# A change to a kernel

A Trainium2 kernel in Tile. Each change is traced through the code before it is run; then its result is given, and at the end why.

## The inputs

From the reference program:

~~~python
D_MODEL = 2048
BATCH = 1
SEQ = 512
DEPTH = 1
MEM_LEN = 256
EPS = 1e-6
NEG = -1e30
BIG = 1e30
NSA_HEADS = 8
NSA_KV_HEADS = 2
NSA_GROUP = NSA_HEADS // NSA_KV_HEADS
NSA_DK = 128
NSA_DV = 128
CMP_LEN = 32
CMP_STRIDE = 16
CMP_HIDDEN = 256
SEL_BLOCK = 64
SEL_TOP = 16
WINDOW = 512
NSA_QBLOCK = 64
GLA_HEADS = 4
GLA_DK = 128
GLA_DV = 256
GLA_GATE_RANK = 16
GLA_GATE_NORM = 16.0
GLA_CHUNK = 64
D_MIX = NSA_HEADS * NSA_DV + GLA_HEADS * GLA_DV
MEM_HEADS = 4
MEM_DH = 128
D_FF = -(-8 * D_MODEL // (3 * 256)) * 256
IN_SIZES = (
    NSA_HEADS * NSA_DK,
    NSA_KV_HEADS * NSA_DK, NSA_KV_HEADS * NSA_DV,
    NSA_KV_HEADS * NSA_DK, NSA_KV_HEADS * NSA_DV,
    NSA_KV_HEADS * NSA_DK, NSA_KV_HEADS * NSA_DV,
    3 * NSA_HEADS,
    GLA_HEADS * GLA_DK, GLA_HEADS * GLA_DK,
    GLA_HEADS * GLA_DV,
    GLA_GATE_RANK,
    GLA_HEADS * GLA_DV,
)
D_IN = sum(IN_SIZES)
kernel_name = 'hymba_nsa_gla_alibi_memory_block'
~~~

The reference program's inputs, by name, type and shape:

~~~text
x: float32 [1, 512, 2048]
mem: float32 [1, 256, 2048]
g_mix: float32 [1, 2048]
w_in: float32 [1, 2048, 5672]
b_nsa_gate: float32 [1, 24]
g_q: float32 [1, 128]
g_kc: float32 [1, 128]
g_ks: float32 [1, 128]
g_kw: float32 [1, 128]
pe_k: float32 [1, 32, 128]
pe_v: float32 [1, 32, 128]
w_ck1: float32 [1, 4096, 256]
w_ck2: float32 [1, 256, 128]
w_cv1: float32 [1, 4096, 256]
w_cv2: float32 [1, 256, 128]
g_nsa_out: float32 [1, 128]
w_gk2: float32 [1, 16, 512]
b_gk: float32 [1, 512]
g_gla_out: float32 [1, 256]
w_out: float32 [1, 2048, 2048]
g_cross: float32 [1, 2048]
g_mem: float32 [1, 2048]
w_cq: float32 [1, 2048, 512]
w_ck: float32 [1, 2048, 512]
w_cv: float32 [1, 2048, 512]
g_cq: float32 [1, 128]
g_ck: float32 [1, 128]
w_co: float32 [1, 512, 2048]
g_ffn: float32 [1, 2048]
w_gu: float32 [1, 2048, 11264]
w_down: float32 [1, 5632, 2048]
~~~

## The kernel

This version passes the check below. Parts that the changes do not touch are left out, as marked.

~~~python
import math
from contextlib import ExitStack
import numpy as np
import concourse.bass as bass
import concourse.tile as tile
from concourse import mybir
from concourse._compat import with_exitstack
F32 = mybir.dt.float32
F32R = mybir.dt.float32r
U32 = mybir.dt.uint32
AF = mybir.ActivationFunctionType
OP = mybir.AluOpType
AX = mybir.AxisListType
T = 512
D = 2048
KT = D // 128
MEM = 256
NT = T // 128
D_FF = 5632
NF = D_FF // 128
KP = KT // 2
NB = D_FF // 512
AHEAD = 150
EVICT = 170
NK = NF // 2
NH = 8
GH = 4
GATE_NORM = 16.0
# ... lines 29 to 35 stand in the diff
IN_ORDER = (1, 2, 8, 3, 9, 4, 10, 5, 11, 6, 12, 7, 13)
TOFF = (0, 512, 896, 1152)
W_SUM, W_NORM, W_LEVEL = 3, 2, 2
FIRST_SUM, LAST_SUM = 70, 576
WARM = 18
X_AT = ("KV", (7, 9, 13, 12, 14, 0, 8, 3, 2, 11)), ("KS", (15, 4, 5, 6)), ("q1", (1,)), ("on", (10,))
OC = "M", "M", "on", "KV"
SV = {}
_n = 0
for _name, _w in (("g_mix", 16), ("g_cross", 16), ("g_mem", 16), ("g_ffn", 16), ("g_q", 1), ("g_kc", 1),
                  ("g_ks", 1), ("g_kw", 1), ("g_nsa", 1), ("g_gla", 2), ("b_gk", 4), ("g_cq", 1), ("g_ck", 1),
                  ("b_gate", 24), ("pe_k", 32), ("pe_v", 32), ("eps", 1), ("one", 1), ("valid", 4)):
    SV[_name] = (_n, _n + _w)
    _n += _w
NSV = _n
@with_exitstack
def hybrid_block(ctx: ExitStack, tc: tile.TileContext, x_t, mem_t, sv, cmat, umask, w_a, w_r67, w_v, w_vg, w_v3,
                 w_vsw, w_gk2, w_c1, w_c2, w_out, w_cq, w_ck, w_cv, w_co, w_gu, w_down, y_t):
    nc = tc.nc
    V, S, G, PE = nc.vector, nc.scalar, nc.gpsimd, nc.tensor
    const = ctx.enter_context(tc.tile_pool(name="const", bufs=1))
    held = ExitStack()
    pool_b = held.enter_context(tc.tile_pool(name="sbb", bufs=1))
    first = ExitStack()
    pool = first.enter_context(tc.tile_pool(name="sba", bufs=1, side="right"))
    LATE = {"X", "P", "PH", "PL", "Q", "n", "e", "st", "ss", "sm", "mn", "cf"}
    dram = ctx.enter_context(tc.tile_pool(name="dram", bufs=8, space=bass.MemoryType.DRAM))
    psp = ctx.enter_context(tc.tile_pool(name="ps", bufs=1, space=bass.MemoryType.PSUM))
    def sb(shape, tag, bufs, dt=F32):
        return (pool_b if tag in LATE else pool).tile(shape, dt, name=tag, tag=tag, bufs=bufs)
    def small(tag, bufs):
        return sb([128, 32], tag, bufs)
    def triple(tag):
        return small(tag, 2)[:, :3 * NT].rearrange("p (a i) -> p a i", i=NT)
    for tag, n, bufs in (("wh", 1024, 3), ("wl", 1024, 3), ("w", 1024, 4), ("KS", 544, 4)):
        sb([128, n], tag, bufs, F32R if tag in ("wh", "wl") else F32)
    ones_r = pool.tile([128, 128], F32R, name="ones_r")
    for tag, bufs in (("KV", 12), ("on", 3), ("q1", 2), ("rs", 1)):
        sb([128, 512], tag, bufs)
    cm = pool.tile([128, 640], F32, name="cm")
    vc = pool.tile([96, 256], F32R, name="vc")
    sb([128, NT, 32], "pc", 1)
    sb([128, 512], "M", 4)
    sb([128, NT, 3, 32], "pc3", 1)
    def bank(tag):
        return psp.tile([128, 512], F32, name=tag, tag=tag, bufs={"mm": 3, "s": 2, "t": 2, "o": 1}[tag])
    BUFS = {"X": 32, "KV": 12, "M": 4, "Q": 4, "st": 6, "e": 2, "q1": 2, "n": 3, "on": 3, "rs": 1, "ss": 1}
    def row(tag, dt=F32):
        return sb([128, 512], tag, BUFS[tag], dt)
    last_mm = [None]
    def mm(*args, **kw):
        last_mm[0] = PE.matmul(*args, **kw)
    class Flows:
        def __init__(self):
            self.now, self.live, self.marks = 0, [], []
        def start(self, gen):
            f = [0, gen]
            self.live.append(f)
            self.step(f)
# ... lines 95 to 99 left out
        def tick(self):
# ... lines 101 to 103 left out
            for f in list(self.live):
                if f[0] <= self.now:
                    self.step(f)
        def until(self, ready):
            while not ready():
                self.tick()
        def drain(self):
            self.until(lambda: not self.live)
    flows = Flows()
    td = [dram.tile([128, 2048], F32, name="td", tag="td", bufs=NK) for kp in range(NK)]
    def add_quarters(j, accumulate):
        dst = [td[i % NK][:, 1024 * (i // NK):1024 * (i // NK) + 1024] for i in (j, j - NK)]
        def go():
            if accumulate:
                i = G.dma_start(dst[0], dst[1] if j >= NK else w_down[1, j], accum_op=OP.add, max_dma_last_dim=2048)
# ... lines 119 to 125 left out
    def add_block(kp, k):
        d = gu0[kp]
        def go():
            if k == 0:
                i = G.dma_start(d, w_gu[0, kp])
            else:
                dst, src = ((d[:, 512:1536], w_gu[0, kp, :, 1024:2048]), (d[:, 1536:2048], d[:, 512:1024]),
                            (d[:, 0:512], d[:, 1536:2048]))[k - 1]
                i = G.dma_start(dst, src, accum_op=OP.add, max_dma_last_dim=2048)
# ... lines 135 to 141 left out
    for n, (_, go) in enumerate(turns):
        flows.marks.append((FIRST_SUM + n * (LAST_SUM - FIRST_SUM) // len(turns), go))
# ... lines 144 to 149 left out
    def split(hi, lo, src, gain=None):
        if gain is None:
            last_split[:] = S.copy(hi, src), V.tensor_sub(lo, src, hi)
        else:
            S.activation(hi, src, AF.Copy, scale=gain)
            V.scalar_tensor_tensor(lo, src, gain, hi, op0=OP.mult, op1=OP.subtract)
    def split_row(src, gain=None, tag="X"):
        pair = row(tag, F32R), row(tag, F32R)
        split(*pair, src, gain)
        return pair
    class Weights:
        def __init__(self, src, cols, cut=1024, ahead=400, raws=(), step=1024):
            self.src, self.cols, self.cut, self.step, self.raws, self.parts = src, cols, cut, step, raws, []
            self.fetched = {}
            if ahead:
                with tc.high_priority(offset=ahead):
# ... lines 166 to 171 left out
        def fetch(self, p, i=None):
            a, cs = self.pieces(p)
            if p not in self.fetched:
                self.fetched[p] = sb([128, 1280], *self.raws[p]) if self.raws else sb([128, 1024], "w", 4)
            for c in cs if i is None else cs[i:i + 1]:
                nc.sync.dma_start(self.fetched[p][:, c], self.src[:, a + c.start:a + c.stop])
        def load(self):
            p = len(self.parts)
            if p not in self.fetched:
                self.fetch(p)
            raw = self.fetched.pop(p)
            hi, lo = sb([128, 1024], "wh", 3, F32R), sb([128, 1024], "wl", 3, F32R)
            for c in self.pieces(p)[1]:
                split(hi[:, c], lo[:, c], raw[:, c])
            self.parts.append((hi, lo))
        def __call__(self, a, n):
            if a // self.cut == len(self.parts):
                self.load()
            hi, lo = self.parts[a // self.cut]
            c = a % self.cut
            return hi[:, c:c + n], lo[:, c:c + n]
    def mm3(ps, lhs, rhs, start, stop, again=False):
        mm(ps, lhs[0], rhs[0], start=start, stop=False, skip_group_check=again)
        mm(ps, lhs[0], rhs[1], start=False, stop=False, skip_group_check=again)
# ... lines 196 to 201 stand in the diff
    gates = pool.tile([128, NT, 24], F32, name="gates")
    fold = pool.tile([128, 64], F32, name="fold")
    S.dma_start(vecs, sv)
    S.preload_act_table_set("natural_log_exp_and_others")
    dist, cdist = cm[:, 0:512], cm[:, 512:640]
    def vec(name, i=0, p=slice(0, 128)):
        a = SV[name][0] + i
        return vecs[p, a:a + 1]
    eps, one = vec("eps"), vec("one")
    ones = pool.tile([128, 64], F32, name="ones")
    G.memset(ones, 1.0)
    warm = bank("s")
    for i in range(WARM):
        mm(warm[:64, :64], ones, ones, start=True, stop=True)
    for a in (0, 64):
        S.copy(ones_r[:, a:a + 64], ones)
    gains = held_vecs[:, NSV:NSV + 2]
    V.tensor_scalar(gains[:, 0:1], vec("g_q"), -HEAD_SCALE, None, op0=OP.mult)
    V.tensor_scalar(gains[:, 1:2], vec("g_cq"), HEAD_SCALE, None, op0=OP.mult)
    g_q, g_cq = gains[:, 0:1], gains[:, 1:2]
    def inv_rms(dst, src, n, tmp):
        S.activation(dst, src, AF.Ln, bias=eps, scale=1.0 / n)
        S.activation(dst, dst, AF.Exp, scale=-0.5)
        S.activation(tmp, dst, AF.Square)
        V.scalar_tensor_tensor(tmp, src, n * EPS, tmp, op0=OP.add, op1=OP.mult)
        V.tensor_scalar(tmp, tmp, -0.5 / n, 1.5, op0=OP.mult, op1=OP.add)
        V.tensor_mul(dst, dst, tmp)
    def column_sums(sq, cols=T, tag="n", ps="s", wait=1):
        hi, lo = row(tag, F32R)[:, :cols], row(tag, F32R)[:, :cols]
        split(hi, lo, sq)
        yield wait
        ps = bank(ps)[:, :cols]
        mm(ps, ones_r, hi, start=True, stop=False)
        mm(ps, ones_r, lo, start=False, stop=True)
        return ps
    def token_norm(ss, n, cols=T):
        rs = row("rs")[:, :cols]
        ps = yield from column_sums(ss, cols)
        inv_rms(rs, ps, n, row("n")[:, :cols])
        return rs
    def token_norm_col(ss, n, tiles, more=None):
        ps = bank("s")
        for i in range(tiles):
            mm(ps[:, i:i + 1], ss[:, 128 * i:128 * i + 128], one, start=True, stop=more is None)
            if more is not None:
                mm(ps[:, i:i + 1], more[:, 128 * i:128 * i + 128], one, start=False, stop=True)
        rc = const.tile([128, 8], F32, name="rc", tag="rc", bufs=4)[:, :tiles]
        inv_rms(rc, ps[:, :tiles], n, const.tile([128, 32], F32, name="rt", tag="rt", bufs=1)[:, :tiles])
        return rc
    def head_norm(ps, rs, gain, dst, cols=T):
        q1 = row("q1")[:, :cols]
        if len(rs.shape) == 3:
            V.tensor_mul(q1.rearrange("p (a n) -> p a n", a=2), ps.rearrange("p (a n) -> p a n", a=2), rs)
        else:
            V.tensor_mul(q1, ps, rs)
        sq = row("n")[:, :cols]
        S.activation(sq, q1, AF.Square)
        pn = yield from column_sums(sq, cols, wait=W_SUM)
        r, t = row("n")[:, :cols], row("n")[:, :cols]
        inv_rms(r, pn, 128, t)
        if isinstance(dst, tuple):
            V.scalar_tensor_tensor(t, q1, gain, r, op0=OP.mult, op1=OP.mult)
            split(*dst, t)
        else:
            V.scalar_tensor_tensor(dst, q1, gain, r, op0=OP.mult, op1=OP.mult)
    def wide(dt=F32):
        return sb([128, 544], "KS", 4, dt)
    def project(w, src, cols=T, m=128):
        ps = bank("mm")
        for kt in range(len(src)):
            mm3(ps[:m, :cols], w(m * kt, m), src[kt], start=kt == 0, stop=kt == len(src) - 1)
            if kt % (2 * T // cols) == 1:
                flows.tick()
        return ps[:m, :cols]
    def natural(src, lhs, cols, n, before=None, after=None, tags=("mm", "mm", "o", "mm"), each=1):
        banks_ = [bank(tags[i]) for i in range(n // each)]
        acc = [banks_[i // each][:, cols * (i % each):cols * (i % each) + 512 // each] for i in range(n)]
        for kq in range(4):
            if before:
                before(kq)
            w = Weights(src[kq], 4 * cols, 1024 // cols * cols)
            for k in range(4):
                kt = 4 * kq + k
                for i in range(n):
                    mm3(acc[i][:, :cols], lhs(kt, i), w(cols * k, cols), start=kt == 0 and i % each == 0,
                        stop=kt == KT - 1 and i % each == each - 1)
                    if i % 2:
                        flows.tick()
            if after:
                after(kq)
        return acc
    def natural_end(acc, a, b, r, dst):
        out = []
        for i, t in enumerate(acc):
            d = dst(i)
            out.append(d)
            if isinstance(d, tuple):
                split(*d, t[:, a:b], r[:, i:i + 1])
            else:
                S.activation(d, t[:, a:b], AF.Copy, scale=r[:, i:i + 1])
        return out
# ... lines 303 to 310 left out
    def load_mem(kt):
# ... lines 312 to 315 left out
        pair = row("X", F32R), row("X", F32R)
        for k in range(2):
            p = part(pair, MEM * k, MEM)
            split(*p, t[:, MEM * k:MEM * k + MEM], vec("g_mem", kt + k))
            mg.append(p)
        squares.append(t)
# ... lines 322 to 335 left out
    def mem_lhs(kt, i):
        if kt == len(mg):
            load_mem(kt)
        return part(mg[kt], 128 * i, 128)
# ... lines 340 to 348 left out
    def mem_norm():
        s = mem["ss"][:, :MEM]
        V.tensor_add(s, s, mem["ss"][:, MEM:])
        yield 6
        mem["col"] = token_norm_col(s, D, 2)
    def mem_values(acc):
        while "col" not in mem:
            yield 1
        for i, t in enumerate(natural_end(acc, 0, 512, mem["col"], lambda i: row("Q"))):
            memkv["v", i] = spill(t)
    def mem_keys(acc):
        while "col" not in mem:
            yield 1
        r = mem["col"]
        kn = sb([128, 64], "kn", 1)
        ssq, sc, tmp = [kn[:, 8 * i:8 * i + 8] for i in range(3)]
        for i in range(2):
            sq = row("n")
            S.activation(sq, acc[i], AF.Square, scale=r[:, i:i + 1])
            V.reduce_sum(ssq[:, 4 * i:4 * i + 4], sq.rearrange("p (h d) -> p h d", d=128), axis=AX.X)
        inv_rms(sc, ssq, 128, tmp)
        rows = []
        for i in range(2):
            V.tensor_scalar(sc[:, 4 * i:4 * i + 4], sc[:, 4 * i:4 * i + 4], r[:, i:i + 1], None, op0=OP.mult)
            t = row("Q")
            V.tensor_mul(t.rearrange("p (h d) -> p h d", d=128), acc[i].rearrange("p (h d) -> p h d", d=128),
                         sc[:, 4 * i:4 * i + 4, None].to_broadcast([128, 4, 128]))
            rows.append(t)
        yield 8
        for a in range(2):
            tp = bank("t")
            for h in range(2):
                for i in range(2):
                    c = MEM * h + 128 * i
                    PE.transpose(tp[:, c:c + 128], rows[i][:, 256 * a + 128 * h:256 * a + 128 * h + 128], ident)
            ck = row("Q")
            S.activation(ck, tp, AF.Copy, scale=vec("g_ck"))
            memkv["k", a] = spill(ck)
            yield 1
    acc_v = [bank("mm"), bank("o")]
    acc_k = [bank("t"), bank("t")]
    for kq in range(4):
        if kq:
            with tc.high_priority(offset=40):
# ... lines 393 to 396 left out
        else:
            wv = Weights(w_cv[kq], 2048, ahead=0, raws=(("P", 2), ("P", 2)), step=1024 if kq else 512)
            wk = Weights(w_ck[kq], 2048, ahead=0, raws=(("PH", PTB), ("PL", PTB)), step=1024 if kq else 512)
        if kq:
            with tc.high_priority(offset=20):
# ... lines 402 to 404 left out
        if kq == 3:
            flows.start(mem_norm())
# ... lines 407 to 411 left out
        for k in range(4):
# ... lines 413 to 415 left out
            flows.tick()
            for i in range(2):
                mm3(acc_k[i], mem_lhs(kt, i), wk(512 * k, 512), start=kt == 0, stop=kt == KT - 1)
            flows.tick()
    flows.start(mem_values(acc_v))
    flows.start(mem_keys(acc_k))
    nc.sync.dma_start(ident, cmat[:, 0:128])
    nc.sync.dma_start(cm, cmat[:, 128:768])
    xg = []
    ss = row("ss")
    def load_x(kt):
        xr = row("st")
        with tc.high_priority(offset=100):
            nc.sync.dma_start(xr, x_t[:, kt, :])
        xg.append(split_row(xr, vec("g_mix", kt)))
# ... lines 431 to 436 left out
    def x_ahead(kq):
        while len(xg) < min(4 * kq + 4, KT):
            load_x(len(xg))
        if kq == 3:
            flows.start(x_norm())
    def x_lhs(kt, i):
        return part(xg[kt], 128 * i, 128)
    norm = {}
    def x_norm():
        yield 8
        norm["row"] = yield from token_norm(ss, D)
        norm["col"] = token_norm_col(ss, D, NT)
    acc = natural(w_v, x_lhs, 512, NT, x_ahead)
    acc_3 = natural(w_v3, x_lhs, 256, NT, tags=("t", "t"), each=2)
    flows.until(lambda: "col" in norm)
# ... lines 452 to 462 stand in the diff
    def gate_logits(acc):
        S.copy(gk2, gkr)
        V.tensor_sub(gk2[64:96], gkr[64:96], gk2[64:96])
        al = row("q1").rearrange("p (i n) -> p i n", i=NT)
        G.memset(al, 0.0)
        a = SV["b_gate"][0]
        for i in range(NT):
            r = rc[:, i:i + 1]
            for c in range(0, 96, 32):
                V.tensor_scalar(al[:, i, c:c + 16], acc[i][:, :16], r, None, op0=OP.mult)
            V.scalar_tensor_tensor(gates[:, i], acc[i][:, 16:40], r, vecs[:, a:a + 24], op0=OP.mult, op1=OP.add)
        yield 2
        S.activation(gates, gates, AF.Exp, scale=-1.0)
        V.tensor_scalar(gates, gates, 1.0, None, op0=OP.add)
        V.reciprocal(gates, gates)
        gcmp = gates.rearrange("p i (h b) -> p i h b", b=3)[:, :, :, 0]
        va = SV["valid"][0]
        V.tensor_mul(gcmp, gcmp, vecs[:, va:va + NT][:, :, None].to_broadcast([128, NT, NH]))
        yield 2
        pg = bank("t")
        for i in range(NT):
            PE.transpose(pg[:96, 128 * i:128 * i + 128], al[:, i, :96], ident)
# ... lines 485 to 495 stand in the diff
    glas = []
    def gla_head(h, qk):
        c, u = row("KV"), row("KV")
        while "ga" not in norm:
            yield 1
        pz = bank("s")
        mm(pz, gk2[:, 128 * h:128 * h + 128], ga, start=True, stop=True)
        b = vec("b_gk", h)
        t1 = row("n")
        S.activation(t1, pz, AF.Abs, bias=b)
        S.activation(t1, t1, AF.Exp, scale=-1.0)
        S.activation(t1, t1, AF.Ln, bias=one)
        la = row("q1")
# ... lines 509 to 520 stand in the diff
        at = sb([128, 1280], "P", 2)
# ... lines 522 to 575 stand in the diff
                mm(ps[:, 0:256], qk[:, 0:128], qk[:, 256:512], start=True, stop=True)
                mm(ps[:, 256:512], qk[:, 128:256], qk[:, 256:512], start=True, stop=True)
                V.tensor_copy(at[:, 640:1152], ps)
            elif s == 128:
                mm(ps[:, 0:128], qk[:, 0:128], qk[:, 128:256], start=True, stop=True)
                mm(ps[:, 128:256], qk[:, 256:384], qk[:, 384:512], start=True, stop=True)
# ... lines 582 to 591 stand in the diff
            ready = prepare(s)
            yield W_LEVEL
            if before:
                products(*before)
            before = s, ready
        yield W_LEVEL
        products(*before)
        yield W_LEVEL
        off = (512, 896, 1152)
        os = []
        for m in range(2):
            o = bank("t" if m else "o")
            col = 256 * (h % 2) + 128 * m
            for j in range(NT):
                v = vl[h // 2][j][:, col:col + 128]
                mm(o[:, 128 * j:128 * j + 128], v, at[:, 128 * j:128 * j + 128], start=j == 0, stop=j in (0, 3))
                if j < 3:
                    n = 128 * (3 - j)
                    mm(o[:, 128 * j + 128:512], v, at[:, off[j]:off[j] + n], start=j == 0, stop=False)
            os.append(o)
            yield 1
        sq, s1 = row("on"), row("on")
        S.activation(sq, os[0], AF.Square)
        S.activation(s1, os[1], AF.Square)
        V.tensor_add(sq, sq, s1)
        pn = yield from column_sums(sq, T, "on", "s", W_SUM)
        r = row("on")
# ... lines 619 to 634 stand in the diff
        a = SV[pe][0] + 8 * lu
        p8 = vecs[:, a:a + 8][:, :, None].to_broadcast([128, 8, 31])
        l0, n0 = 8 * (lu % 2), lu // 2
        for kv in range(2):
            src = us[kv].rearrange("p (n l) -> p l n", l=16)
            V.tensor_add(blk[:, :, 32 * kv:32 * kv + 31], src[:, l0:l0 + 8, n0:n0 + 31], p8)
        halves = []
        for a in range(0, 8, 4):
            t = row("Q", F32R)
            t4 = t.rearrange("p (l r n) -> p l r n", r=2, n=64)
            split(t4[:, :, 0], t4[:, :, 1], blk[:, a:a + 4])
            halves.append(t)
        return halves
    def compress_unit(acc, which, lu, halves):
        w = Weights(w_c1[which, lu], 2048)
        for l in range(8):
            c = 128 * (l % 4)
            hi, lo = w(256 * l, 256)
            both = (acc[:, :256], halves[l // 4][:, c:c + 128], hi)
            high = (acc[:64, :256], halves[l // 4][:, c:c + 64], lo)
            first, last = lu == 0 and l == 0, lu == 3 and l == 7
            for i, m in enumerate((both, high) if first else (high, both)):
                mm(*m, start=first and i == 0, stop=last and i == 1)
            if l % 4 == 3:
                flows.tick()
    def compress_end(acc):
        a = row("q1")[:, :256]
        S.copy(a, acc[:, :256])
        yield 1
        pre = acc[:64, 256:]
        mm(pre, fold, a, start=True, stop=True)
        h1 = row("q1")[:64, :256]
        S.activation(h1, pre, AF.Exp, scale=-1.0)
        V.tensor_scalar(h1, h1, 1.0, None, op0=OP.add)
        V.reciprocal(h1, h1)
        V.tensor_mul(h1, pre, h1)
        yield 2
# ... lines 672 to 674 left out
        ht = sb([128, 2, 64], "ht", 1)
        V.tensor_copy(ht, pt[:, :128].rearrange("p (m n) -> p m n", n=64))
        yield 1
        return ht
    def short_rows(n):
        us = []
        for kv in range(2):
            ps = in_tile(n + kv)
            u = row("KV")
            V.tensor_mul(u, ps, rs)
            us.append(u)
# ... lines 686 to 690 left out
    def finish(gen, name):
        yield from gen
        done.add(name)
    def compressed_keys(acc):
        ht = yield from compress_end(acc)
        pk = bank("t")
        for m in range(2):
            mm(pk[:, :64], c2[:, 0, m, :], ht[:, m, :], start=m == 0, stop=m == 1)
        sk = sb([128, 64], "sk", 1)
        S.activation(sk, pk[:, :64], AF.Square)
        pn = yield from column_sums(sk, 64)
        rk = sb([128, 64], "rk", 1)
        inv_rms(rk, pn[:, :64], 128, sk)
        V.scalar_tensor_tensor(sk, pk[:, :64], vec("g_kc"), rk, op0=OP.mult, op1=OP.mult)
        for kv in range(2):
            split(*part(keys[0][kv], 0, 32), sk[:, 32 * kv:32 * kv + 32])
    def compressed_values(acc):
        ht = yield from compress_end(acc)
        h3 = row("q1")[:, :384].rearrange("p (m n) -> p m n", m=2)
        for m in range(2):
            V.tensor_copy(h3[:, m].rearrange("p (k r n) -> p k r n", k=2, r=3),
                          ht[:, m].rearrange("p (k n) -> p k n", k=2)[:, :, None, :].to_broadcast([128, 2, 3, 32]))
        yield 1
        pv = bank("t")
        for kv in range(2):
            for m in range(2):
                mm(pv[:96, 128 * kv:128 * kv + 128], h3[:, m, 96 * kv:96 * kv + 96], c2[:, 1, m, :],
                   start=m == 0, stop=m == 1)
        S.copy(vc, pv[:96, :256])
        V.tensor_sub(vc[32:64], pv[32:64, :256], vc[32:64])
    us = short_rows(8)
    acc = bank("t")
    for b in range(2):
        for kv in range(2):
            pair = compress_blocks(us, "pe_k", 2 * b + kv)
            ps = in_tile(12 + 2 * b + kv)
            keys[b][kv] = (row("KV", F32R), row("KV", F32R)) if b else (wide(F32R), wide(F32R))
            flows.start(finish(head_norm(ps, rs, vec(("g_ks", "g_kw")[b]), part(keys[b][kv], 0 if b else 32, T)),
                               ("k", b, kv)))
            compress_unit(acc, 0, 2 * b + kv, pair)
    flows.start(finish(compressed_keys(acc), "kc"))
    def nsa_head(h, ps):
        kv = h // 4
        slope = 2.0 ** -(h + 1)
        qn = row("Q", F32R), row("Q", F32R)
# ... lines 736 to 738 left out
        yield W_SUM
        pn = bank("s")
        for i in range(NT):
            mm(pn[:, i:i + 1], sq[:, 128 * i:128 * i + 128], one, start=True, stop=True)
# ... lines 743 to 746 left out
        V.tensor_mul(sc, sc, rc)
        V.reciprocal(sl, sc)
        V.tensor_scalar(sl, sl, slope, None, op0=OP.mult)
        V.tensor_scalar(neg, sc, -1.0, None, op0=OP.mult)
        yield W_NORM
        while not {"kc", ("k", 0, kv), ("k", 1, kv)} <= done or h and ("s", h - 1) not in done:
            yield 1
# ... lines 754 to 759 left out
        pc, pc3 = sb([128, NT, 32], "pc", 1), sb([128, NT, 3, 32], "pc3", 1)
        def visible(i, s):
            V.scalar_tensor_tensor(pc[:, i], cdist[:, 32 * i:32 * i + 32], sl[:, i:i + 1], s, op0=OP.mult, op1=OP.add)
        def weigh_blocks():
            V.tensor_reduce(mn[:, 0, :], pc, axis=AX.X, op=OP.min)
            V.tensor_sub(pc, mn[:, 0, :][:, :, None].to_broadcast([128, NT, 32]), pc)
            V.tensor_mul(pc, pc, sc[:, :, None].to_broadcast([128, NT, 32]))
            S.activation(pc, pc, AF.Exp)
            V.reduce_sum(sm[:, 0, :], pc, axis=AX.X)
            coefficients(0)
            V.tensor_mul(pc3, pc[:, :, None, :].to_broadcast([128, NT, 3, 32]),
                         cf[:, 0, :][:, :, None, None].to_broadcast([128, NT, 3, 32]))
        ps_ = []
        def scale(b):
            coefficients(1 + b)
            for i in range(NT):
                n = 128 * (i + 1)
                pi = ps_[b][:, POFF[i]:POFF[i] + n]
                V.tensor_scalar(pi, pi, cf[:, 1 + b, i:i + 1], None, op0=OP.mult)
        for b in range(2):
            p = sb([128, 1280], "P", 2)
            ps_.append(p)
            for i in range(NT):
                n = 128 * (i + 1)
                pi = p[:, POFF[i]:POFF[i] + n]
                S.activation(pi, dist[:, 512 - n:], AF.Copy, scale=sl[:, i:i + 1])
                s = bank("s")
                q = part(qn, 128 * i, 128)
                c = 32 if b == 0 and i < 3 else 0
                mm3(s[:, :c + n], q, part(keys[b][kv], 0 if b or c else 32, c + n), start=True, stop=True)
                if c and i == 0:
                    mm3(s[:, 160:192], part(qn, 384, 128), part(keys[0][kv], 0, 32), start=True, stop=True)
# ... lines 792 to 796 left out
                V.tensor_tensor_reduce(pi, s, pi, scale=1.0, scalar=3e38, op0=OP.add, op1=OP.min, accum_out=m)
                V.tensor_mul(m, m, sc[:, i:i + 1])
                S.activation(pi, pi, AF.Exp, bias=m, scale=neg[:, i:i + 1], accum_out=sm[:, 1 + b, i:i + 1])
                yield 2 if h < NH - 1 else 1
            if b == 0:
                weigh_blocks()
            scale(b)
        done.add(("s", h))
        while "vc" not in done or h and ("a", h - 1) not in done:
            yield 1
# ... lines 807 to 810 left out
        S.copy(pcs, pct[:96])
        V.tensor_sub(pcs[64:], pct[64:96], pcs[64:])
        o = None
        for b in range(2):
            pt = sb([128, 1280], "PH", PTB, F32R), sb([128, 1280], "PL", PTB, F32R)
            def turn(j):
# ... lines 817 to 821 left out
                split(*part(pt, TOFF[j], n), tp[:, :n])
            def weigh(j):
                n = 128 * (NT - j)
                mm3(o[:, 128 * j:], part(vsw[j], 256 * b + 128 * kv, 128), part(pt, TOFF[j], n),
                    start=False, stop=b == 1 and j == NT - 1)
            turn(0)
            yield 2
            if b == 0:
                o = bank("o")
                mm(o, vc[:, 128 * kv:128 * kv + 128], pcs, start=True, stop=False)
            for j in range(1, NT):
                turn(j)
                weigh(j - 1)
                yield 2
            weigh(NT - 1)
        done.add(("a", h))
        t = row("st" if h < 4 else "M")
        S.copy(t, o)
        sq = row("on")
        S.activation(sq, t, AF.Square)
        pn = yield from column_sums(sq, T, "on", "t", W_SUM)
        r = row("on")
        inv_rms(r, pn, 128, row("on"))
        V.scalar_tensor_tensor(t, t, vec("g_nsa"), r, op0=OP.mult, op1=OP.mult)
        mix[h] = spill(t) if h < 4 else t
    us = short_rows(10)
    flows.start(nsa_head(0, in_tile(16)))
    acc_c = bank("t")
    pairs = []
    acc = natural(w_vsw, x_lhs, 512, NT, lambda kq: pairs.append(compress_blocks(us, "pe_v", kq)),
                  lambda kq: compress_unit(acc_c, 1, kq, pairs[kq]))
    vsw = natural_end(acc, 0, 512, rc, lambda i: (row("KV", F32R), row("KV", F32R)))
    flows.start(finish(compressed_values(acc_c), "vc"))
    def swish_gate(m, ps):
# ... lines 856 to 858 left out
        V.tensor_mul(r1, ps, rs)
        S.activation(e, r1, AF.Exp, scale=-1.0)
        S.activation(e, e, AF.Ln, bias=one)
        S.activation(e, e, AF.Exp, scale=-1.0)
# ... lines 863 to 865 left out
    for n in IN_ORDER:
        ps = in_tile(16 + n)
# ... lines 868 to 872 left out
    ps = [bank("mm") for _ in range(2)]
# ... lines 874 to 879 left out
    flows.drain()
# ... lines 881 to 894 left out
        ps = project(Weights(w_out[m], 2048), mixp)
# ... lines 896 to 901 left out
            ckp = sb([128, 1280], "P", 2, F32R), sb([128, 1280], "P", 2, F32R)
# ... lines 903 to 913 left out
    rc = []
# ... lines 915 to 917 left out
        r2 = const.tile([128, 8], F32, name="rc", tag="rc", bufs=4)[:, :4]
        V.tensor_mul(r2, r, r)
        rc.extend((r, r2))
    def cross_head(h, ps):
# ... lines 922 to 940 left out
        halves = []
# ... lines 942 to 964 left out
            pt = sb([128, 1280], ("PH", "PL")[b], PTB)[:, :512]
# ... lines 966 to 971 left out
        pair = row(OC[h], F32R), row(OC[h], F32R)
# ... lines 973 to 976 left out
        flows.start(cross_head(h, project(Weights(w_cq[h], 2048, ahead=400 if h < 1 else 100), x1g)))
# ... lines 978 to 990 left out
    flows.drain()
# ... lines 992 to 1040 left out
        with tc.high_priority(offset=60):
# ... lines 1042 to 1044 left out
            hi, lo = sb([128, 1024], "wh", 3, F32R), sb([128, 1024], "wl", 3, F32R)
# ... lines 1046 to 1053 left out
    def square(m):
# ... lines 1055 to 1057 left out
        at = (~0, ~1, 0, 1, ~0, ~1, 0, 1, ~0, ~1, 0, 4, ~2, ~3, ~4, ~5)[m]
# ... lines 1059 to 1064 left out
    for m in range(KT):
# ... lines 1066 to 1072 left out
        if m % 4 == 0:
            x2d.append(dram.tile([128, 2048], F32, name="x2", tag="x2", bufs=4))
# ... lines 1075 to 1164 left out
    def norm_2():
# ... lines 1166 to 1171 left out
        n2 = const.tile([128, 8], F32, name="rc", tag="rc", bufs=4)[:, :NT]
        V.tensor_scalar(n2, rc2, -1.0, None, op0=OP.mult)
        rc2 = rc2, n2
    fence = ()
    for n in range(NB):
        if n == 0:
            u, c11 = [sb2("C") for _ in range(2)], [sb2("C") for _ in range(2)]
            def evict_unsummed():
                with tc.high_priority(offset=EVICT), behind(*last_split):
                    for i in range(2):
                        fa = S.copy(u[i], b1[i])
# ... lines 1183 to 1191 left out
            bu, b2, b3 = [bank("mm"), bank("mm")], [bank("mm"), bank("o")], []
# ... lines 1193 to 1195 left out
        else:
            b1 = c11 = [bank("mm"), bank("mm")]
            bu = [bank("s"), bank("s")]
            b2 = [bank("t"), bank("t")]
            b3 = [bank("mm"), bank("o")]
            phase(lambda kp: weights_1(n, kp), (bu, b1, b2, b3), PHASE_1, (2, 3, 1, 0), (1, 0, 2, 3), True, AHEAD, {},
                  fence)
            u = [sb2("C") for _ in range(2)]
        c22 = [sb2("C") for _ in range(2)]
        with tc.high_priority(offset=EVICT):
            for i in range(2):
                if n:
                    fa = S.copy(u[i], b1[i])
# ... lines 1209 to 1221 left out
        g1, g2 = [sb2("C") for _ in range(2)], [sb2("C") for _ in range(2)]
        with tc.high_priority(offset=EVICT):
            for i in range(2):
                fa = S.activation(g1[i], c11[i], AF.Silu, scale=rc2[0][:, i:i + 1])
# ... lines 1226 to 1230 left out
        for i in range(2):
            S.activation(g2[i], g2[i], AF.Silu, scale=rc2[0][:, 2 + i:3 + i])
        for i in range(2):
            V.scalar_tensor_tensor(g1[i], u[i], rc2[1][:, i:i + 1], g1[i], op0=OP.mult, op1=OP.mult)
        for i in range(2):
            V.scalar_tensor_tensor(g2[i], c22[i], rc2[1][:, 2 + i:3 + i], g2[i], op0=OP.mult, op1=OP.mult)
# ... lines 1237 to 1257 left out
    def move_h(step, kp):
        fetch, split_ = [], []
        if step == 0:
            fetch = [first_step[k] for k in first_step if kp == k - 2]
            split_ = [(first_step[k], kp - k) for k in first_step if kp in (k, k + 1)]
            if kp == 9:
                fetch.append(5)
            if kp == 11:
                split_.append((5, 0))
        else:
# ... lines 1268 to 1271 left out
            elif kp in (3, 4, 7, 8, 11, 12, 15, 16, 19, 20, 21):
# ... lines 1273 to 1280 left out
    def load_w(step, kp):
        with tc.high_priority(offset=AHEAD):
# ... lines 1283 to 1287 left out
            elif step == 1:
                nc.sync.dma_start(x, w_down[0, kp])
                nc.sync.dma_start(y, w_down[1, kp])
            elif step == 2:
# ... lines 1292 to 1299 left out
            w.append(split_cols(raw, 1024, 1024))
# ... lines 1301 to 1306 left out
    def down_product(step, r, kp, which):
        a, c = STEPS[step][r], 256 * (kp % 4)
        fresh = (step, r) != (2, 0)
        for x in which:
            i, j = quad[x]
            mm3(banks[r][x], part(groups[a, kp // 4], c + 128 * i, 128), part(dw[step, kp][r], 512 * j, 512),
                start=fresh and kp == 0, stop=kp == NK - 1, again=not fresh)
    res = {}
    def turn_x2(m):
        b, j = m // 8, m % 8 // 4
        if m % 8 == 0:
            res[1, b] = [sb1("T2") for _ in range(4)]
            if b:
                res[0, b] = [sb2("C") for _ in range(4)]
            else:
                res[0, b] = [sb2("PA") for _ in range(4)]
        ps = bank("t")
        for i in range(NT):
            PE.transpose(ps[:, 128 * i:128 * i + 128], x2p[m][:, 128 * i:128 * i + 128], ident)
        for i in range(NT):
            S.copy(res[i // 2, b][2 * (i % 2) + j][:, 128 * (m % 4):128 * (m % 4) + 128], ps[:, 128 * i:128 * i + 128])
# ... lines 1328 to 1331 left out
    def gather(op, a, b, src, x, last=False):
        op(res[a, b][x], res[a, b][x], src[x])
# ... lines 1334 to 1340 left out
    SETS = ("mm", "o", "t", "t"), ("s", "s", "mm", "mm")
# ... lines 1342 to 1350 left out
    for step, plan in enumerate(STEPS):
        rs_ = range(len(plan))
        for kp in range(NK):
            if step or kp % 2 == 0:
                load_w(step, kp)
            if kp == 1:
# ... lines 1357 to 1360 left out
                elif step == 2:
# ... lines 1362 to 1371 left out
            elif 1 < kp < NK - 2:
# ... lines 1373 to 1384 left out
            pending = [(ADD, 0, 1, banks[0])]
        elif step == 1:
            pending = [(ADD, 0, 0, banks[0]), (ADD, 0, 1, banks[1]), (ADD, 1, 1, banks[1])]
        elif step == 2:
            u = [sb2("C") for x in range(4)]
            for x in range(4):
                S.copy(u[x], banks[0][x])
            pending = [(SUB, 1, 1, banks[1]), (ADD, 1, 0, banks[1]),
                       (SUB, 1, 1, u, True), (SUB, 0, 1, u, True), (ADD, 1, 0, u)]
_OUT = (4, 128, 2048)
def _a_tiles(w):
    k, n = w.shape
    return np.ascontiguousarray(w.reshape(k // 128, 128, n // 128, 128).transpose(2, 1, 0, 3)).reshape(
        n // 128, 128, k)
def _b_group(w):
    return np.ascontiguousarray(w.reshape(4, 4, 128, w.shape[1]).transpose(0, 2, 1, 3)).reshape(4, 128, -1)
# ... lines 1401 to 1407 stand in the diff
    t = p[:, None, None] + 128 * np.arange(4)[None, :, None]
    n = np.arange(32)[None, None, :]
# ... lines 1410 to 1420 stand in the diff
    f = np.float32
    w_in = a["w_in"][0]
    cols = {}
    o = 0
    for name, n in (("q", 1024), ("k_c", 256), ("v_c", 256), ("k_s", 256), ("v_s", 256), ("k_w", 256), ("v_w", 256),
                    ("g", 24), ("q_l", 512), ("k_l", 512), ("v_l", 1024), ("a_l", 16), ("r_l", 1024)):
        cols[name] = w_in[:, o:o + n]
        o += n
    tiles = []
    for h in range(GH):
        tiles += [cols["q_l"][:, 128 * h:128 * h + 128], cols["k_l"][:, 128 * h:128 * h + 128]]
    for name in ("k_c", "v_c", "k_s", "k_w", "q"):
        tiles.append(cols[name])
    tiles.append(cols["r_l"][:, :768])
    w_a = _a_tiles(np.concatenate(tiles, axis=1))
    v_l = cols["v_l"]
    w_vg = _b_group(np.concatenate([cols["a_l"], cols["g"], v_l[:, 512:768]], axis=1))
    w_gk2 = np.zeros((3, 32, 512), f)
    w_gk2[:, :16] = a["w_gk2"]
    def col(v):
        return v.reshape(-1, 128).T
    sv = np.zeros((128, NSV), f)
# ... lines 1443 to 1448 left out
    put("g_gla", col(a["g_gla_out"][0]))
    put("b_gate", a["b_nsa_gate"])
    put("pe_k", a["pe_k"][0].T)
    put("pe_v", a["pe_v"][0].T)
    put("eps", 1e-6)
    put("one", 1.0)
    put("valid", (np.arange(128)[:, None] + 128 * np.arange(4)[None, :] >= 31).astype(f))
    def c1(w):
        return np.ascontiguousarray(w.reshape(4, 8, 128, 256).transpose(0, 2, 1, 3)).reshape(4, 128, 2048)
    def c2(w):
        return w.reshape(2, 128, 128).transpose(1, 0, 2)
    gu = a["w_gu"][0]
    g4 = gu.reshape(KP, 2, 128, 2, NB, 512)
    wgu = np.ascontiguousarray(np.stack([g4[:, 1, :, 0], g4[:, 1, :, 1], g4[:, 0, :, 1], g4[:, 0, :, 0]], axis=2)
                               .transpose(3, 0, 1, 2, 4)).reshape(NB, KP, 128, 2048)
    dn = a["w_down"][0]
    wdn = np.ascontiguousarray(dn.reshape(NK, 2, 128, 2, 1024).transpose(1, 3, 0, 2, 4)).reshape(4, NK, 128, 1024)
    cm, um = _constants()
    return {
        "x_t": np.ascontiguousarray(a["x"][0].T.reshape(KT, 128, T).transpose(1, 0, 2)),
        "mem_t": np.ascontiguousarray(a["mem"][0].T.reshape(KT, 128, MEM).transpose(1, 0, 2)).reshape(128, KT * MEM),
        "sv": sv, "cmat": cm, "umask": um, "w_a": w_a, "w_r67": np.ascontiguousarray(cols["r_l"][:, 768:].reshape(KT, 128, 256).transpose(1, 0, 2)).reshape(128, -1),
        "w_v": _b_group(v_l[:, :512]), "w_vg": w_vg,
        "w_v3": _b_group(v_l[:, 768:]), "w_vsw": _b_group(np.concatenate([cols["v_s"], cols["v_w"]], axis=1)),
        "w_gk2": w_gk2.reshape(96, 512),
        "w_c1": np.stack([c1(a["w_ck1"][0]), c1(a["w_cv1"][0])]),
        "w_c2": np.ascontiguousarray(np.stack([c2(a["w_ck2"][0]), c2(a["w_cv2"][0])], axis=1)),
        "w_out": _a_tiles(a["w_out"][0].reshape(KT, 128, D)[list(MIX_ORDER)].reshape(D, D)), "w_cq": _a_tiles(a["w_cq"][0]), "w_ck": _b_group(a["w_ck"][0]),
        "w_cv": _b_group(a["w_cv"][0]), "w_co": np.ascontiguousarray(_a_tiles(a["w_co"][0]).reshape(8, 2, 128, 512).transpose(0, 2, 1, 3))
        .reshape(8, 128, 1024), "w_gu": wgu, "w_down": wdn,
    }
def kernel(**inputs):
# ... lines 1481 to 1484 left out
    args = [nc.dram_tensor(k, v.shape, mybir.dt.from_np(v.dtype), kind="ExternalInput").ap()
            for k, v in arrays.items()]
    args.append(nc.dram_tensor("out_0_dram", _OUT, F32, kind="ExternalOutput").ap())
# ... lines 1488 to 1490 left out
    return r.results[0]["out_0_dram"].reshape(1, T, D)
~~~

## The check

Each version is built for the chip and then run in the instruction-level simulator with its race detector on. The run must end, and the outputs must be finite and agree with the reference within bounds. A version can fail by a data race, a semaphore race, a deadlock, NaN or inf, wrong values, a read of memory that it has not written, or a refusal by the build. The simulator fills memory that was never written with NaN and refuses most reads of bytes that still belong to an earlier tile. Tile gives a tile its slot at its first write; tiles of one tag take their slots in the order in which the code first writes them, while other ready work may be reordered; a deadlock over slots is found when the kernel is built. The race detector takes semaphore waits and drains, with what follows from them, as order. Queue order serves between TensorE's matmuls and transposes, except in the row-tile case below; on another engine it does not order a compute instruction's write after an earlier compute instruction's read, whatever the distance. It also counts as data races, when nothing orders them, two engines on one PSUM bank and 32-partition quadrant, reads included; two matmuls from different row tiles of one tiling mode into one bank and quadrant; and two Pool instructions in which different Q7 cores both read or both write the same 16 partitions, the cores being counted from each operand's start partition. A wait on an engine's compute instruction covers its earlier compute instructions. Most reads of SBUF or PSUM bytes last written under another tensor's name are refused, padding included.

## Change 1, to the kernel above

~~~diff
--- before.py
+++ after.py
@@ -29,7 +29,8 @@
 EPS = 1e-6
 HEAD_SCALE = 128.0 ** -0.5
 LEVELS = (64, 32, 16, 8, 4, 2, 1)
-UM = {s: 128 + 64 * n for n, s in enumerate(LEVELS)}
+UM = {s: (n // 5, 256 * (n % 5)) for n, s in enumerate(LEVELS)}
+UM[0] = 1, 512
 POFF = (0, 128, 384, 768)
 PTB = 1
 MIX_ORDER = (0, 1, 4, 5, 2, 3, 8, 9, 10, 11, 12, 6, 13, 14, 15, 7)
@@ -196,6 +197,12 @@
         mm(ps, lhs[1], rhs[0], start=False, stop=stop, skip_group_check=again)
     def part(pair, a, n):
         return pair[0][:, a:a + n], pair[1][:, a:a + n]
+    def view(t, at, *dims):
+        return bass.AP(tensor=t.tensor, offset=t.offset + at, ap=[list(t.ap[0])] + [list(d) for d in dims])
+    def early(t, s):
+        return view(t, 0, (2 * s, 128 // s), (256 + s, 2), (1, s))
+    def late(t, s):
+        return view(t, s, (2 * s, 128 // s), (256 - s, 2), (1, s))
     held_vecs = const.tile([128, 192], F32, name="vecs")
     vecs = held_vecs[:, :NSV]
     ident = const.tile([128, 128], F32, name="ident")
@@ -452,11 +459,32 @@
     rs, rc = norm["row"], norm["col"]
     rc2 = small("rc2", 1)[:, :NT]
     V.tensor_mul(rc2, rc, rc)
-    vl = [natural_end(acc, 0, 512, rc, lambda i: row("KV"))]
-    um = [row("M").bitcast(U32) for _ in range(2)]
+    flip, flip_r = row("on")[:, :128], row("on", F32R)[:, :128]
+    nc.sync.dma_start(flip, cmat[:, 768:896])
+    S.copy(flip_r, flip)
+    def to_rows(pair, n):
+        ps = bank("t")[:, :n]
+        for i, t in enumerate(pair):
+            mm(ps, flip_r, t[:, :n], start=i == 0, stop=i == 1)
+        return ps
+    turned = [0]
+    def turn_values(rows):
+        for i in (2, 3):
+            yield 2
+            t = row("KV")
+            S.copy(t, to_rows(rows[i], T))
+            rows[i] = t
+        turned[0] += 1
+    def value_row(i):
+        return row("KV") if i < 2 else (row("Q", F32R), row("Q", F32R))
+    def half(t, a):
+        return part(t, a, 256) if isinstance(t, tuple) else t[:, a:a + 256]
+    vl = [natural_end(acc, 0, 512, rc, value_row)]
+    flows.start(turn_values(vl[0]))
+    um = [sb([128, 1280], tag, PTB).bitcast(U32) for tag in ("PH", "PL")]
     gkr, gk2, ga = row("st")[:96], row("M", F32R)[:96], row("M", F32R)[:96]
-    for i in range(2):
-        nc.sync.dma_start(um[i], umask[:, 512 * i:512 * i + 512])
+    nc.sync.dma_start(um[0], umask[:, :1280])
+    nc.sync.dma_start(um[1][:, :640], umask[:, 1280:])
     nc.sync.dma_start(gkr, w_gk2)
     def in_tile(n):
         return project(Weights(w_a[n], 2048), xg)
@@ -485,11 +513,13 @@
         S.copy(ga, pg[:96])
         V.tensor_sub(ga[32:64], pg[32:64], ga[32:64])
         norm["ga"] = ga
-    v23 = [row("KV") for _ in range(NT)]
-    natural_end(acc_3, 0, 256, rc, lambda i: v23[i][:, 256:])
+    flows.until(lambda: turned[0])
+    v23 = [value_row(i) for i in range(NT)]
+    natural_end(acc_3, 0, 256, rc, lambda i: half(v23[i], 256))
     acc = natural(w_vg, x_lhs, 296, NT, tags=("s", "s", "o", "t"))
-    natural_end(acc, 40, 296, rc, lambda i: v23[i][:, :256])
+    natural_end(acc, 40, 296, rc, lambda i: half(v23[i], 0))
     flows.start(gate_logits(acc))
+    flows.start(turn_values(v23))
     vl.append(v23)
     V.tensor_add(fold, ident[:, :64], ident[:, 64:])
     mix = [None] * KT
@@ -509,12 +539,13 @@
         V.tensor_scalar(la, pz, b, 0.0, op0=OP.add, op1=OP.min)
         V.tensor_sub(la, la, t1)
         for j in range(0, T, 64):
-            V.tensor_tensor_scan(c[:, j:j + 64], ones, la[:, j:j + 64], 0.0, op0=OP.mult, op1=OP.add)
+            d = c[:, j:j + 64] if j < 256 else view(c, j // 128 * 128 + 127 - j % 128, (-1, 64))
+            V.tensor_tensor_scan(d, ones, la[:, j:j + 64], 0.0, op0=OP.mult, op1=OP.add)
         ends = small("ends", 2)
         e64, e128 = ends[:, :8], ends[:, 8:12]
-        c8 = c.rearrange("p (n s) -> p n s", s=64)
-        V.tensor_copy(e64, c8[:, :, 63])
-        V.tensor_sub(u.rearrange("p (n s) -> p n s", s=64), e64[:, :, None].to_broadcast([128, 8, 64]), c8)
+        V.tensor_copy(e64.rearrange("p (b n) -> p b n", b=2), view(c, 63, (193, 2), (64, 4)))
+        V.tensor_sub(u.rearrange("p (n s) -> p n s", s=64), e64[:, :, None].to_broadcast([128, 8, 64]),
+                     c.rearrange("p (n s) -> p n s", s=64))
         while len(qk) < 2:
             yield 1
         q, k = qk
@@ -522,54 +553,54 @@
         G.memset(at[:, :512], 0.0)
         diag = at[:, :512].rearrange("p (j i) -> p j i", i=128)
         def place(s, ps):
+            t, a = UM[s]
             if s == 0:
-                m = um[0][:, 0:128][:, None, :].to_broadcast([128, NT, 128])
+                m = um[t][:, a:a + 128][:, None, :].to_broadcast([128, NT, 128])
                 V.copy_predicated(diag, m, ps.rearrange("p (j i) -> p j i", i=128))
                 return
-            c = UM[s]
-            m = um[c // 512][:, c % 512:c % 512 + 64].rearrange("p (n s) -> p n s", s=s)
-            k = 64 // s
-            d = at[:, :512].rearrange("p (j n t s) -> p j n t s", j=NT, t=2, s=s)[:, :, :, 1]
-            V.copy_predicated(d, m[:, None].to_broadcast([128, NT, k, s]),
-                              ps[:, :256].rearrange("p (j n s) -> p j n s", j=NT, s=s))
+            V.copy_predicated(late(at, s), um[t][:, a:a + 256].rearrange("p (n b s) -> p n b s", b=2, s=s),
+                              ps[:, :256].rearrange("p (n b s) -> p n b s", b=2, s=s))
         yield 1
         ps = bank("s")
         for j in range(NT):
             b = slice(128 * j, 128 * j + 128)
             mm(ps[:, b], k[:, b], q[:, b], start=True, stop=True)
         place(0, ps)
-        def level(s, ex):
-            def v(t):
-                return t.rearrange("p (n t s) -> p n t s", t=2, s=s)
-            V.tensor_mul(v(ex)[:, :, 0], v(k)[:, :, 0], v(ex)[:, :, 0])
-            V.tensor_mul(v(ex)[:, :, 1], v(q)[:, :, 1], v(ex)[:, :, 1])
-            return ex
         def prepare(s):
             ex = row("e")
-            e4 = ex.rearrange("p (n t s) -> p n t s", t=2, s=s)
-            sign = 1.0
-            if s >= 64:
-                src = [t.rearrange("p (n t s) -> p n t s", t=2, s=s) for t in (u, c)]
             if s > 64:
-                e = e64 if s == 128 else e128
-                half = s // 2
-                ev = e.rearrange("p (n t) -> p n t", t=2)
-                cv_ = c.rearrange("p (n t s) -> p n t s", t=2, s=half)[:, :, 1]
-                uv_ = u.rearrange("p (n t s) -> p n t s", t=2, s=half)[:, :, 0]
-                shp = [128, T // s, half]
-                V.tensor_add(cv_, cv_, ev[:, :, 0:1].to_broadcast(shp))
-                V.tensor_add(uv_, uv_, ev[:, :, 1:2].to_broadcast(shp))
+                e4 = ex.rearrange("p (n t s) -> p n t s", t=2, s=s)
                 if s == 128:
+                    cv_, uv_ = late(c, 64), early(u, 64)
+                    V.tensor_add(cv_, cv_, view(e64, 0, (2, 2), (5, 2), (0, 64)))
+                    V.tensor_add(uv_, uv_, view(e64, 1, (2, 2), (3, 2), (0, 64)))
+                    ev = e64.rearrange("p (n t) -> p n t", t=2)
                     V.tensor_add(e128, ev[:, :, 0], ev[:, :, 1])
-            elif s < 64:
-                c3 = c.rearrange("p (n s) -> p n s", s=2 * s)
-                V.tensor_sub(ex.rearrange("p (n s) -> p n s", s=2 * s), c3,
-                             c3[:, :, s - 1:s].to_broadcast([128, T // (2 * s), 2 * s]))
-                src = [e4, e4]
-                sign = -1.0
-            S.activation(e4[:, :, 0], src[0][:, :, 0], AF.Exp, scale=sign / GATE_NORM)
-            S.activation(e4[:, :, 1], src[1][:, :, 1], AF.Exp, scale=1.0 / GATE_NORM)
-            return level(s, ex)
+                else:
+                    ev = e128.rearrange("p (n t) -> p n t", t=2)
+                    cv_ = c.rearrange("p (n t s) -> p n t s", t=2, s=128)[:, :, 1]
+                    uv_ = u.rearrange("p (n t s) -> p n t s", t=2, s=128)[:, :, 0]
+                    V.tensor_add(cv_, cv_, ev[:, :, 0:1].to_broadcast([128, 2, 128]))
+                    V.tensor_add(uv_, uv_, ev[:, :, 1:2].to_broadcast([128, 2, 128]))
+                halves = [(e4[:, :, t], *[x.rearrange("p (n t s) -> p n t s", t=2, s=s)[:, :, t] for x in (y, z)])
+                          for t, y, z in ((0, u, k), (1, c, q))]
+                signs = 1.0, 1.0
+            else:
+                src = u, c
+                signs = 1.0, 1.0
+                if s < 64:
+                    m = row("n")
+                    d = (256, 2), (2 * s, 128 // s), (1, 2 * s)
+                    V.tensor_sub(view(m, 0, *d), view(c, 0, *d), view(c, s - 1, (257, 2), (2 * s, 128 // s), (0, 2 * s)))
+                    src = m, m
+                    signs = -1.0, 1.0
+                e4 = [ex[:, x:x + 256].rearrange("p (n b s) -> p n b s", b=2, s=s) for x in (0, 256)]
+                halves = [(e4[t], f(src[t], s), f(z, s)) for t, f, z in ((0, early, k), (1, late, q))]
+            for (e, y, z), sign in zip(halves, signs):
+                S.activation(e, y, AF.Exp, scale=sign / GATE_NORM)
+            for e, y, z in halves:
+                V.tensor_mul(e, z, e)
+            return ex
         def products(s, qk):
             ps = bank("s")
             if s == 256:
@@ -582,10 +613,8 @@
                 V.tensor_copy(at[:, 512:640], ps[:, 0:128])
                 V.tensor_copy(at[:, 1152:1280], ps[:, 128:256])
             else:
-                for j in range(NT):
-                    blk = qk[:, 128 * j:128 * j + 128]
-                    mm(ps[:, 64 * j:64 * j + 64], blk, blk.rearrange("p (n t s) -> p n t s", t=2, s=s)[:, :, 1],
-                       start=True, stop=True)
+                for a in (0, 128):
+                    mm(ps[:, a:a + 128], qk[:, a:a + 128], qk[:, 256 + a:384 + a], start=True, stop=True)
                 place(s, ps)
         before = None
         for s in LEVELS + (128, 256):
@@ -619,16 +648,20 @@
         inv_rms(r, pn, 256, row("on"))
         for m in range(2):
             t = row("st")
-            V.scalar_tensor_tensor(t, os[m], vec("g_gla", m), r, op0=OP.mult, op1=OP.mult)
+            for d, a in ((t[:, :256], 0), (view(t, 383, (128, 2), (-1, 128)), 256)):
+                f = (lambda x: x) if a == 0 else (lambda x: x.rearrange("p (j i) -> p j i", i=128))
+                V.scalar_tensor_tensor(d, f(os[m][:, a:a + 256]), vec("g_gla", m), f(r[:, a:a + 256]), op0=OP.mult,
+                                       op1=OP.mult)
             mix[8 + 2 * h + m] = spill(t)
     for h in range(GH):
         qk = []
         flows.start(gla_head(h, qk))
-        q, k = row("Q"), row("Q")
-        V.scalar_tensor_tensor(q, in_tile(2 * h), HEAD_SCALE, rs, op0=OP.mult, op1=OP.mult)
-        qk.append(q)
-        V.tensor_mul(k, in_tile(2 * h + 1), rs)
-        qk.append(k)
+        for j, scale in ((2 * h, HEAD_SCALE), (2 * h + 1, 1.0)):
+            ps, t = in_tile(j), row("Q")
+            V.scalar_tensor_tensor(t[:, :256], ps[:, :256], scale, rs[:, :256], op0=OP.mult, op1=OP.mult)
+            V.scalar_tensor_tensor(view(t, 383, (128, 2), (-1, 128)), ps[:, 256:].rearrange("p (j i) -> p j i", i=128),
+                                   scale, rs[:, 256:].rearrange("p (j i) -> p j i", i=128), op0=OP.mult, op1=OP.mult)
+            qk.append(t)
     def compress_blocks(us, pe, lu):
         blk = row("e").rearrange("p (l n) -> p l n", n=64)
         G.memset(blk, 0.0)
@@ -1401,7 +1434,8 @@
 def _constants():
     f = np.float32
     p = np.arange(128)
-    cm = np.zeros((128, 768), f)
+    cm = np.zeros((128, 896), f)
+    cm[:, 768:] = np.eye(128, dtype=f)[::-1]
     cm[:, 0:128] = np.eye(128, dtype=f)
     d = p[:, None] + 384 - np.arange(512)[None, :]
     cm[:, 128:640] = np.where(d >= 0, d, 1e33)
@@ -1410,11 +1444,13 @@
     cd = np.where((t >= 16 * n + 31) & (n < 31), t - (16 * n + 15.5), 1e33)
     cm[:, 640:768] = cd.reshape(128, 128)
     j, i = p[:, None], p[None, :]
-    um = np.zeros((128, 1024), np.uint32)
-    um[:, :128] = j == i
+    um = np.zeros((128, 1920), np.uint32)
+    um[:, 1792:] = j == i
     for s in LEVELS:
-        late = p[p % (2 * s) >= s][None, :]
-        um[:, UM[s]:UM[s] + 64] = (j // (2 * s) == late // (2 * s)) & (j % (2 * s) < s)
+        n, b, _ = np.meshgrid(np.arange(128 // s), np.arange(2), np.arange(s), indexing="ij")
+        t, a = UM[s]
+        um[:, 1280 * t + a:1280 * t + a + 256] = (
+            (j // (2 * s) == (n % (64 // s)).reshape(1, -1)) & (j // s % 2 == b.reshape(1, -1)))
     return cm, um
 def _pack(inputs):
     a = {k: np.asarray(v) for k, v in inputs.items()}
~~~

### Trace

1. Hunks in order.
 - Constants: `UM` becomes (tile, column) pairs, with `UM[0] = 1, 512`.
 - Helpers: `view`, `early` and `late`, which are hand-built access patterns.
 - After `rc2`: a flip matrix in tag "on", `to_rows` in PSUM tag "t", and `turn_values` writing KV rows. `value_row` gives KV for i<2 and a Q pair for i≥2. `um` moves from M to PH/PL.
 - v23: `flows.until(lambda: turned[0])` stands ahead of its evacuation, and a second `turn_values` is started.
 - `gla_head`: scan direction, `e64`, masks, levels, products, and the reversed output write.
 - q/k rows: reversed blocks 2 and 3.
 - Host: `cm` grows to 896 columns and `um` to 1920.

2. Masks. `um` has 1920 = 1280 + 640 columns. Levels n=0..4 lie in tile 0 at 0..1024, n=5,6 in tile 1 at 0 and 256, and the eye is at 1792 = 1280+512. The two DMAs load `[:, :1280]` and 640 columns, so every column that `place` reads is written.

3. `early`/`late`, with s=32. Early b=0, n=0 covers 0..31, and b=1 covers 288..319, the second half of a reversed group. Late b=0 covers 32..63 and b=1 covers 256..287. With token order reversed in blocks 2 and 3, the second half is the earlier one, which is right. The last n=3 ends at 32+192+224+31=479 for late b=1 and at 511 for early b=1, both inside 512.

4. Do product rows land on the right key partitions? Compact column n·2s + b·s + i of the early half is the row. For b=0 it equals position n·2s+i in block 0. For b=1 it equals n·2s+s+i in block 2. Piece a=128 serves blocks 1 and 3 likewise. The mask demands `j // s % 2 == b` and `j // (2 * s) == n % (64 // s)`, which selects exactly those rows. The cross terms in ps between blocks 0 and 2 are masked out.

5. Scan. j=256 gives start 256+127=383 with step -1, so 383..320. j=320 gives 319..256. j=448 gives 447..384. Ends are read at 63,127,191,255 and, with the step of 193, at 256,320,384,448. Each is the last-written element of its chunk. For s<64 the reference is s-1 forward and s-1+257=256+s reversed, the last early element in both.

6. Levels 128 and 256. `late(c, 64)` adds e64[0],[2] for b=0 and [5],[7] for b=1, which are the early chunks. `early(u, 64)` adds [1],[3] and [4],[6], the late chunks. `e128` sums neighbouring pairs, which is independent of their order. The s=256 additions go by whole blocks. Values hold.

7. Values and output. `flip_r` is symmetric, so each matmul gives row 127-m, and hi plus lo accumulate under one start. The output view at 383 step -1 undoes the reversal for both blocks. `r` comes from sums in the same reversed order and is read with the same pattern as `os`. Arithmetic closes.

8. PSUM tag "t" has two banks. Who holds them when `to_rows` first writes? `acc_3 = natural(w_v3, x_lhs, 256, NT, tags=("t", "t"), each=2)` stands before the new code. With n=4 and each=2 it makes `banks_ = [bank("t"), bank("t")]`, both written by its matmuls. Bank A carries i=0,1 and bank B carries i=2,3. Their only printed readers are in `natural_end(acc_3, 0, 256, rc, lambda i: half(v23[i], 256))`.

9. Where does the first turn stand? `flows.start(turn_values(vl[0]))` runs to `yield 2`. Then `flows.until(lambda: turned[0])` ticks until both trips have been emitted. Trip i=2 does `t = row("KV")` and `S.copy(t, to_rows(rows[i], T))`, with `ps = bank("t")[:, :n]`. Trip i=3 does the same. Only after that does the code reach the evacuation of `acc_3`. So the first `to_rows` matmul is a third "t" tile and needs bank A or B released.

10. Can the scheduler evacuate `acc_3` first, as other ready work? Take bank B. Its readers write `v23[2]` and `v23[3]`, each `(row("Q", F32R), row("Q", F32R))`. Tag Q has 4 slots. `vl[0][2]` and `vl[0][3]` hold all four, and their last readers are the very `to_rows` matmuls waiting for a bank. So bank B cannot be freed first.

11. Bank A. Its readers write `v23[0]` and `v23[1]`, which are `row("KV")`. Tag KV has 12 slots, so capacity is no obstacle. The order of first writes is: `vl[0][0]`, `vl[0][1]`, turned row 2, turned row 3, `v23[0]`, `v23[1]`. Tiles of a tag get their slots in that order. `v23[0]` therefore waits for the first write of the turned rows, which is `S.copy(t, to_rows(...))`. That copy needs the flip matmul, which needs bank A or B. The cycle closes: flip matmul → bank "t" → evacuation of `acc_3` → KV turn order (or Q slot) → turned copy → flip matmul.

12. Does anything else free a "t" bank? `mem_keys` tiles were written before `acc_3` or they would be further tiles in the same queue, so they give no extra bank. `gate_logits` and `acc` with tag "t" come later. None shortens `acc_3`'s life.

13. Second turn, briefly. `natural(w_vg, ...)` holds one "t" bank, and `natural_end(acc, 40, ...)` and `gate_logits` read it. `in_tile(0)` ticks eight times, so both v23 trips are emitted before q claims a Q slot. `flip_r` keeps one of the three "on" slots until then, before any head's "on" rows. No second cycle is visible.

14. PH/PL. `um` keeps both single-buffer tags until the last head's `place(1, ...)`. After the last k row some 50 ticks of `short_rows` and compression pass before `nsa_head(0)` starts, against roughly thirty for a head, so its `pt` comes after the mask reads.

15. Weighing. Index arithmetic, masks and reversals hold. The one fault is the placement of `flows.until(lambda: turned[0])` before `acc_3` is evacuated, with both "t" banks held and the evacuation itself queued behind the turn in tags KV and Q. It does not depend on timing, and slot allocation would meet it when the kernel is built. The only doubt is whether bank A's evacuation could overtake in tag KV. The stated order of first writes excludes that. A deadlock over slots is forecast.

Verdict before the run: it deadlocks (chance of passing: 12 in 100).

### Result

The version deadlocked.

~~~text
DeadlockException: Deadlock detected!
Tile P_2327 (needed by I-2328, InstMemset from kernel.py::553) is waiting for a slot of tag 'P' (without tag= or offset=, a tile's tag is its name) of pool 'sbb' (bufs=2); all of that tag's slots are held by P_1779, P_2020.
Tile t_1263 (needed by I-1264, InstMatmult from kernel.py::88) is waiting for a slot of tag 't' (without tag= or offset=, a tile's tag is its name) of pool 'ps' (bufs=2); all of that tag's slots are held by t_988, t_989.
Tile wh_1359 (needed by I-1361, InstTensorCopy from kernel.py::153) is waiting for a slot of tag 'wh' (without tag= or offset=, a tile's tag is its name) of pool 'sba' (bufs=3); all of that tag's slots are held by wh_1291, wh_1297, wh_1353.
Tile Q_1275 (needed by I-1281, InstActivation from kernel.py::155) is waiting for a slot of tag 'Q' (without tag= or offset=, a tile's tag is its name) of pool 'sbb' (bufs=4); all of that tag's slots are held by Q_1246, Q_1247, Q_1250, Q_1251.
Tile w_1481 (needed by I-1482, InstDMACopy from kernel.py::178) is waiting for a slot of tag 'w' (without tag= or offset=, a tile's tag is its name) of pool 'sba' (bufs=4); all of that tag's slots are held by w_1357, w_1413, w_1419, w_1475.
If the tiles on a line above must be live at the same time, raise bufs= for their tag or give some of them another tag.
  line 1524, in kernel: with tile.TileContext(nc) as tc:
~~~

## Trying a fix

Steps 8 to 11 found this: t_1263 is the first flip bank, t_988 and t_989 are `acc_3`'s banks. Q_1275 is `v23[2]`'s, stuck behind `vl[0]`'s four Q tiles. The flip needs a bank outside "t"; "s" is free between `x_norm` and `natural(w_vg, ...)`.

~~~diff
--- before.py
+++ after.py
@@ -464,5 +464,5 @@
     S.copy(flip_r, flip)
     def to_rows(pair, n):
-        ps = bank("t")[:, :n]
+        ps = bank("s")[:, :n]
         for i, t in enumerate(pair):
             mm(ps, flip_r, t[:, :n], start=i == 0, stop=i == 1)
~~~

Both first flips get "s" banks, so their copies release the Q pairs and the KV order advances to `acc_3`'s evacuation. The second turn follows the emitted readers of the w_vg banks, and no `pz` precedes the gate rows. The count of "s" stays two. The remaining risks are what the deadlock hid: PH and PL held by the masks until the last head, and the untested hand-built reversed views. They leave moderate doubt. Chance of passing: 77 in 100.

The patched version passed the check.

The run confirms that moving the flips' bank off "t" lets the build order them, and that the values and the race check hold; the patched version was not run on a chip. It is the flip matmuls, the last readers of the Q pairs, that release them; the copies read only the "s" banks, and by writing the KV rows they let the KV order advance. The patch cures the fault and keeps the whole change. It gives up some freedom in "s": `natural(w_vg, ...)` takes its "s" banks after the first turn's copies, and the second turn shares them with the heads. The code suggests a narrower mend, "s" for the first turn only.

## Why change 1 failed

The deciding rule comes from the statement of Tile under "The check": a slot is given at first write, and tiles of one tag are first written in code order. The message does not name KV, so the first bank's link rests on that rule.

Before the change no flip stood between the matmuls of `acc_3` and its evacuation. The `vl[0]` rows were plain KV rows that nothing had to turn, and `v23` took only KV rows, so the evacuation waited for no further "t" bank.

On a chip. The build stops while the instructions are being ordered, so no program exists and nothing reaches a chip.

The trace in hindsight. The forecast was right. The message confirms the "t" and Q holders; KV order remains inferred.

Step 14 is false in "some 50 ticks". `project` ticks 8 times per tile. Two tiles of `short_rows(8)`, four in the compression loop, two of `short_rows(10)` and `in_tile(16)` make 9 tiles, or 72. Four `compress_unit` calls add 2 each, giving 80 before `nsa_head(0)` starts. That widens the margin the step relied on. It also rests partly on left-out lines of `tick` and `short_rows`. The same step says that `um` keeps both tags until `place(1, ...)`; that holds only for PL, since the PH tile has levels 64 to 4 and its last reader is `place(4, ...)`, which changes nothing in the verdict. The patched version passed with these tags as they stood.

To carry over. When a new flow takes a bank or row from a shared tag and the code then waits for it with `flows.until`, list which tiles hold every slot of that tag at that point. Check whether their readers are written only after the wait and, through their output tags, queue behind the flow's own tiles.
